# A change to a kernel

A Trainium2 kernel in Tile. Each change is traced through the code before it is run; then its result is given, and at the end why.

## The inputs

From the reference program:

~~~python
D_MODEL = 1024
BATCH = 1
SEQ = 2048
DEPTH = 1
GRID_W = 64
CTX_LEN = 256
D_MIX = D_MODEL
RET_DIM = 64
RET_WIDTH = D_MIX // 2
RET_HEADS = RET_WIDTH // RET_DIM
RWKV_DIM = 64
RWKV_WIDTH = D_MIX - RET_WIDTH
RWKV_HEADS = RWKV_WIDTH // RWKV_DIM
DECAY_LORA = 64
ICLR_LORA = 64
GATE_LORA = 128
CHUNK = 128
CONV_W = 3
N_EXPERTS = 16
EC_CAPACITY = 2
D_EXPERT = D_MODEL
ROPE_BASE = 10000.0
NORM_EPS = 1e-6
RWKV_GN_EPS = 64e-5
RET_COLS = 5 * RET_WIDTH
RWKV_SPLITS = (RWKV_WIDTH, RWKV_WIDTH, RWKV_WIDTH, DECAY_LORA, DECAY_LORA, ICLR_LORA, GATE_LORA, GATE_LORA)
RWKV_COLS = sum(RWKV_SPLITS)
D_IN = RET_COLS + RWKV_COLS
kernel_name = 'hybrid_retention_rwkv7_ecmoe_dit_layer'
_drawn_inputs = setup_inputs
def setup_inputs(seed: int = 0) -> dict:
    key = jax.random.key(seed)
    ks = jax.random.split(key, 24)
    nrm = lambda k, shape, s: s * jax.random.normal(k, shape, jnp.float32)
    L, D, W, E, F = DEPTH, D_MODEL, RWKV_WIDTH, N_EXPERTS, D_EXPERT
    return {
        'x': nrm(ks[0], (BATCH, SEQ, D), 1.0),
        'c': nrm(ks[1], (BATCH, D), 1.0),
        'ctx': nrm(ks[2], (BATCH, CTX_LEN, D), 1.0),
        'c_ctx': nrm(ks[3], (D,), 1.0),
        'w_mod': nrm(ks[4], (L, D, 6 * D), 0.5 * D ** -0.5),
        'b_mod': nrm(ks[5], (L, 6 * D), 0.02),
        'norm_gains': 1.0 + nrm(ks[6], (L, 4, D), 0.1),
        'w_in': nrm(ks[7], (L, D, D_IN), D ** -0.5),
        'rwkv_conv': jnp.array([0.3, 1.0, 0.3], jnp.float32)[None, :, None] + nrm(ks[8], (L, CONV_W, RWKV_COLS), 0.05),
        'rwkv_w0': jnp.linspace(-6.0, -1.0, W, dtype=jnp.float32) + nrm(ks[9], (L, 2, W), 0.1),
        'rwkv_w2': nrm(ks[10], (L, 2, DECAY_LORA, W), 0.5 * DECAY_LORA ** -0.5),
        'rwkv_a0': nrm(ks[11], (L, W), 0.1),
        'rwkv_a2': nrm(ks[12], (L, ICLR_LORA, W), 0.5 * ICLR_LORA ** -0.5),
        'rwkv_g2': nrm(ks[13], (L, 2, GATE_LORA, W), GATE_LORA ** -0.5),
        'rwkv_k_k': 0.85 + nrm(ks[14], (L, W), 0.05),
        'rwkv_k_a': 1.0 + nrm(ks[15], (L, W), 0.05),
        'rwkv_r_k': nrm(ks[16], (L, W), 0.1),
        'rwkv_lnx_w': 1.0 + nrm(ks[17], (L, W), 0.1),
        'rwkv_lnx_b': nrm(ks[18], (L, W), 0.02),
        'w_out': nrm(ks[19], (L, D_MIX, D), D_MIX ** -0.5),
        'w_router': nrm(ks[20], (L, D, E), D ** -0.5),
        'w_gate': nrm(ks[21], (L, E, D, F), D ** -0.5),
        'w_up': nrm(ks[22], (L, E, D, F), D ** -0.5),
        'w_down': nrm(ks[23], (L, E, F, D), F ** -0.5),
    }
def setup_inputs(seed=0):
    import zlib
    import numpy as np
    out = dict(_drawn_inputs(seed))
    spreads = {}
    factors = {'rwkv_lnx_b': 6.423}
    for name, (base, spread) in spreads.items():
        noise = np.random.default_rng([zlib.crc32(name.encode()), seed]).standard_normal(out[name].shape)
        drawn = base * np.exp(spread * noise) if base else spread * noise
        out[name] = __import__('jax').numpy.asarray(drawn.astype(out[name].dtype))
    for name, factor in factors.items():
        out[name] = (out[name] * factor).astype(out[name].dtype)
    return out
~~~

## The kernel

This version passes the check below. Parts that the changes do not touch are left out, as marked.

~~~python
from contextlib import ExitStack
import numpy as np
import concourse.bass as bass
import concourse.tile as tile
from concourse import mybir
from concourse._compat import with_exitstack
F32 = mybir.dt.float32
F32R = mybir.dt.float32r
BF16 = mybir.dt.bfloat16
I32 = mybir.dt.int32
AF = mybir.ActivationFunctionType
OP = mybir.AluOpType
AX = mybir.AxisListType
PSUM = bass.MemoryType.PSUM
D = 1024
T = 2048
TC = 256
HD = 64
W = 512
KT = 8
# ... lines 21 to 27 left out
def constants():
# ... lines 29 to 47 left out
    half = np.stack([(p % 32) < 16, (p % 32) >= 16], 1).astype(f)
# ... lines 49 to 61 left out
    same = p[:, None] // 8 == p[None, :] // 8
# ... lines 63 to 69 left out
def body(ctx: ExitStack, tc, a, out, scratch, stop=None, only=None):
    nc = tc.nc
    g = K()
    consts = ctx.enter_context(tc.tile_pool(name="consts", bufs=1))
    ident = consts.tile([128, 128], F32, name="ident")
# ... lines 75 to 89 left out
    g.r, g.nkk, g.b, g.km = (scratch(n, [4, 128, NTOK]) for n in ("s_r", "s_nkk", "s_b", "s_km"))
    g.sf, g.sb = (scratch(n, [4, 128, NTOK]) for n in ("s_sf", "s_sb"))
# ... lines 92 to 96 left out
    g.rb = scratch("s_rb", [T // 128, 128, 256])
# ... lines 98 to 104 left out
    def columns_phase():
        with ExitStack() as es:
# ... lines 107 to 109 left out
            u.wp = es.enter_context(tc.tile_pool(name="uw", bufs=2))
            u.pps = pps = es.enter_context(tc.tile_pool(name="up", bufs=1, space=PSUM))
# ... lines 112 to 124 left out
            for j in range(2):
                wm.append(pool.tile([128, KT, 256], F32, name="wm", bufs=2))
# ... lines 127 to 133 left out
            cv = a["rwkv_conv"].rearrange("l t n -> (l t) n")
# ... lines 135 to 154 left out
            def turned(tiles, n, k):
                pt = pps.tile([128, 512], F32, name="ht", bufs=2)
# ... lines 157 to 160 left out
                h = one.tile([128, 512], F32, name="hh", bufs=2)
# ... lines 162 to 178 left out
            def tiles_of(s, t0, m):
                src = ctx_d if s else x_d
                return [normed(src, 128, [(0, src[t0 + j:t0 + j + 128, :])]) for j in range(0, m, 128)]
            def new():
                return (big.tile([128, KT, WIDTH], F32R, name="hi"), big.tile([128, KT, WIDTH], F32R, name="lo"))
# ... lines 184 to 194 left out
            def store(s, t0, m, c, hi, lo):
# ... lines 196 to 210 left out
            pt = pps.tile([128, 512], F32, name="pz", bufs=2)
# ... lines 212 to 225 left out
            pt = pps.tile([128, 512], F32, name="pz", bufs=2)
            for j in range(8):
                if j >= 2:
                    wm.append(pool.tile([128, KT, 256], F32, name="wm", bufs=2))
# ... lines 230 to 238 left out
            pr = pps.tile([128, 512], F32, name="pz", bufs=2)
# ... lines 240 to 259 left out
            u.tp = es.enter_context(tc.tile_pool(name="ut", bufs=1))
# ... lines 261 to 264 left out
            for i, segs in enumerate(PARTS):
# ... lines 266 to 271 left out
                nxt = []
# ... lines 273 to 277 left out
    def mod_rows(u, pieces):
        for j in pieces:
            cols = slice(2048 + 256 * j, 2048 + 256 * j + 256)
            acc = u.tp.tile([128, 256], F32, name="macc")
            for k in range(KT):
# ... lines 283 to 288 left out
                else:
                    nc.vector.scalar_tensor_tensor(acc, w, u.csk[:, k, 0:1], acc, op0=OP.mult, op1=OP.add)
# ... lines 291 to 298 left out
    def u_cols(u, hi, lo, pieces, between):
        wp, tp, pps, lnb = u.wp, u.tp, u.pps, u.lnb
# ... lines 301 to 304 left out
        def weights(*cols):
            h = wp.tile([128, KT, 256], F32R, name="whi")
            l = wp.tile([128, KT, 256], F32R, name="wlo")
            n = sum(m for _, m in cols)
            for k in range(0, KT, 2):
# ... lines 310 to 314 left out
                nc.scalar.copy(out=h[:, k:k + 2, :n], in_=raw[:, :, :n])
                nc.vector.tensor_sub(l[:, k:k + 2, :n], raw[:, :, :n], h[:, k:k + 2, :n].bitcast(F32))
            return h, l
        def col_of(s, t0):
            return T + t0 if s else t0
        base_p = tp
        def conv(w, wc, m, pi, prow, dst):
            h, l = w
            s, t0, n, c0 = pieces[pi]
            for o in range(0, n, 256):
                ps = pps.tile([128, 258], F32, name="pu", bufs=3)
                cs_ = slice(c0 + o, c0 + o + 258)
                for k in range(KT):
                    for j, (x, y) in enumerate(((h, hi), (l, hi), (h, lo))):
# ... lines 329 to 331 left out
                d = dst[:m, o:o + 256]
# ... lines 333 to 335 left out
                nc.vector.scalar_tensor_tensor(t2[:m], ps[:m, 0:256], w_[0], t1[:m], op0=OP.mult, op1=OP.add)
                nc.vector.scalar_tensor_tensor(d, ps[:m, 2:258], w_[2], t2[:m], op0=OP.mult, op1=OP.add)
        iclr = tp.tile([128, 4, 768], F32, name="iclr")
        sub = ExitStack()
        tp = sub.enter_context(tc.tile_pool(name="ul", bufs=1, reuse_waits="tile"))
        lw = tp.tile([128, 2, W], F32, name="lw")
# ... lines 342 to 344 left out
        g2 = tp.tile([128, 2, W], F32, name="g2")
        nc.sync.dma_start(out=g2, in_=a["rwkv_g2"].rearrange("l t r n -> r (l t) n"))
        wt = weights((RET + 1536, 128), (RET + 1664, 64))
        for pi, (s, t0, n, _) in enumerate(pieces):
# ... lines 349 to 353 left out
            for hp in range(4):
                cs_ = slice(128 * hp, 128 * hp + 128)
                for d, dst in enumerate((g.sf, g.sb)):
                    ps = pps.tile([128, 512], F32, name="pz", bufs=2)
                    nc.tensor.matmul(ps[:, :n], lw[64 * d:64 * d + 64, 0, cs_], tw[64 * d:64 * d + 64, :n],
                                     start=True, stop=True)
                    sg = tp.tile([128, 512], F32, name="sg", bufs=3)
                    nc.scalar.activation(sg[:, :n], ps[:, :n], AF.Sigmoid,
                                         bias=prm[:, P_W0 + 4 * d + hp:P_W0 + 4 * d + hp + 1])
                    c = col_of(s, t0)
                    nc.scalar.dma_start(out=dst[hp, :, c:c + n], in_=sg[:, :n])
                ps = pps.tile([128, 512], F32, name="pz", bufs=2)
# ... lines 366 to 369 left out
        for pi, (s, t0, n, _) in enumerate(pieces):
            if s:
                continue
            for d in range(2):
                sg = tp.tile([128, 512], F32, name="sg", bufs=3)
                conv(wt, 128 * d, 128, pi, 14 + d, sg)
                nc.scalar.activation(sg[:, :n], sg[:, :n], AF.Sigmoid)
                for j in range(0, n, 128):
                    ps = pps.tile([128, 512], F32, name="pz", bufs=2)
                    nc.tensor.matmul(ps, sg[:, j:j + 128], g2[:, d, :], start=True, stop=True)
                    gt = tp.tile([128, 512], F32, name="gt", bufs=2)
                    nc.scalar.copy(out=gt, in_=ps)
                    nc.scalar.dma_start(out=g.g[d, t0 + j:t0 + j + 128, :], in_=gt)
        sub.close()
        sub = ExitStack()
        tp = sub.enter_context(tc.tile_pool(name="uk", bufs=1, reuse_waits="tile"))
# ... lines 386 to 388 left out
        for bi in range(0, 12, 2):
            if bi == 6:
                between()
            wt = weights(*[(RET + base[nm] + 128 * hp, 128) for nm, hp in blocks[bi:bi + 2]])
            for j in range(2):
                nm, hp = blocks[bi + j]
                if nm == "k":
                    kms[hp] = tp.tile([128, 768], F32, name="km")
                    rks[hp] = tp.tile([128, 768], F32, name="rk")
                for pi, (s, t0, n, _) in enumerate(pieces):
                    if nm == "r" and s:
                        continue
                    c = col_of(s, t0)
                    cv = tp.tile([128, 512], F32, name="cv", bufs=2)
                    conv(wt, 128 * j, 128, pi, base[nm] // 128 + hp, cv)
                    km = kms[hp][:, offs[pi]:offs[pi] + n]
                    if nm == "k":
                        k_piece(u, cv[:, :n], iclr[:, hp, offs[pi]:offs[pi] + n], km, hp, c, n, tp, pps)
                    elif nm == "r":
                        nc.sync.dma_start(out=g.r[hp, :, c:c + n], in_=cv[:, :n])
                        nc.vector.scalar_tensor_tensor(rks[hp][:, offs[pi]:offs[pi] + n], cv[:, :n],
                                                       prm[:, P_RK + hp:P_RK + hp + 1], km, op0=OP.mult, op1=OP.mult)
                    else:
                        hcols = slice(128 * hp, 128 * hp + 128)
                        major = lambda x: x.rearrange("(i p) c -> p i c", p=128)
                        ps = pps.tile([128, 4, 128], F32, name="pz", bufs=2)
                        for i in range(n // 128):
                            nc.tensor.matmul(ps[:, i, :], cv[:, 128 * i:128 * i + 128], centre, start=True, stop=True)
                        vt = tp.tile([128, 4, 128], F32, name="gt", bufs=2)
                        nc.scalar.copy(out=vt[:, :n // 128], in_=ps[:, :n // 128])
# ... lines 419 to 421 left out
                        ps = pps.tile([128, 512], F32, name="pz", bufs=2)
                        nc.tensor.matmul(ps[:, :n], blk, rks[hp][:, offs[pi]:offs[pi] + n], start=True, stop=True)
                        nc.vector.tensor_mul(cv[:, :n], ps[:, :n], cv[:, :n])
                        ps = pps.tile([128, 4, 128], F32, name="pz", bufs=2)
                        for i in range(n // 128):
                            nc.tensor.transpose(ps[:, i, :], cv[:, 128 * i:128 * i + 128], ident)
                        bt = tp.tile([128, 4, 128], F32, name="gt", bufs=2)
                        nc.vector.tensor_add(bt[:, :n // 128], ps[:, :n // 128],
                                             lnb[:, None, hcols].to_broadcast([128, n // 128, 128]))
                        nc.scalar.dma_start(out=major(g.bon[c:c + n, hcols]), in_=bt[:, :n // 128])
        sub.close()
    def k_piece(u, k, ic, km, hp, c, n, tp, pps):
        sq = tp.tile([128, 512], F32, name="sq", bufs=2)
        nc.scalar.activation(sq[:, :n], k, AF.Square, scale=prm[:, P_KK + hp:P_KK + hp + 1])
        ps = pps.tile([128, 512], F32, name="pz", bufs=2)
        nc.tensor.matmul(ps[:, :n], blk, sq[:, :n], start=True, stop=True)
        rn = tp.tile([128, 512], F32, name="rn", bufs=2)
        nc.scalar.activation(rn[:, :n], ps[:, :n], AF.Sqrt)
        nc.vector.tensor_scalar(rn[:, :n], rn[:, :n], 1e-12, None, op0=OP.max)
        nc.vector.reciprocal(rn[:, :n], rn[:, :n])
        nk = tp.tile([128, 512], F32, name="nk", bufs=2)
        nc.vector.scalar_tensor_tensor(nk[:, :n], k, u.nk_k[:, hp:hp + 1], rn[:, :n], op0=OP.mult, op1=OP.mult)
        nc.sync.dma_start(out=g.nkk[hp, :, c:c + n], in_=nk[:, :n])
        b = tp.tile([128, 512], F32, name="b", bufs=2)
        nc.vector.scalar_tensor_tensor(b[:, :n], nk[:, :n], -1.0, ic, op0=OP.mult, op1=OP.mult)
        nc.sync.dma_start(out=g.b[hp, :, c:c + n], in_=b[:, :n])
        t = tp.tile([128, 512], F32, name="sq", bufs=2)
        nc.vector.tensor_scalar(t[:, :n], ic, prm[:, P_KA + hp:P_KA + hp + 1], u.ka1[:, hp:hp + 1],
                                op0=OP.mult, op1=OP.add)
        nc.gpsimd.tensor_mul(km, t[:, :n], k)
        nc.sync.dma_start(out=g.km[hp, :, c:c + n], in_=km)
    if not only:
        columns_phase()
    if stop == "u":
        return
    C = 64
    NB = 256
    g.y = scratch("s_y", [2, T, W])
# ... lines 460 to 476 stand in the diff
            nc.gpsimd.memset(Dn, 0.0)
            nc.gpsimd.memset(Dt, 0.0)
            pc = pps.tile([128, 3, 2, 4, C], F32, name="pC", bufs=1)
            columns = ret_columns(es)
# ... lines 481 to 486 stand in the diff
            class Job:
# ... lines 488 to 549 stand in the diff
                    for q in range(2):
                        for b2 in range(2):
                            r0 = 64 * q + 32 * b2
                            src = ab[r0:r0 + 32, q].rearrange("p m h (y z t) -> p t y z (m h)", y=2, z=2)[:, :, b2]
                            nc.vector.transpose(out=xp[r0:r0 + 32].rearrange("p t j -> p (t j)"), in_=self.rev(src))
                    ma = one.tile([128, 16, 16], F32, name="ma")
                    rj = (lambda x: x[:, :, ::-1]) if d else (lambda x: x)
                    nc.vector.tensor_scalar(ma, rj(xp[:, :, 0:16]), half[:, 0:1], None, op0=OP.mult)
                    nc.vector.scalar_tensor_tensor(ma, rj(xp[:, :, 16:32]), half[:, 1:2], ma, op0=OP.mult, op1=OP.add)
# ... lines 559 to 565 stand in the diff
                                             dm[:, j:j + 1, 0:j + 1].to_broadcast(sh))
                        nc.gpsimd.tensor_add(dm[:, j + 1:16, 0:j + 1], dm[:, j + 1:16, 0:j + 1], tv)
# ... lines 568 to 691 stand in the diff
                    if i == 0:
                        t0, col = T, T
                        y0 = None
                    else:
# ... lines 696 to 717 stand in the diff
        pps = es.enter_context(tc.tile_pool(name="rps", bufs=1, space=PSUM))
        wv = w_in.rearrange("(k p) n -> p k n", p=128)
        rs = pool.tile([128, 20], F32, name="rs", bufs=1)
        nc.sync.dma_start(out=rs, in_=a["c_ret_small"])
        kdec = rs[:, 0:16].rearrange("p (d h) -> p d h", d=2)
        cdec = rs[:, 16:20, None].to_broadcast([128, 4, HD])
        H = [slice(0, 64), slice(64, 128)]
        hc = lambda h: slice(64 * h, 64 * h + 64)
        h8 = lambda x: x.rearrange("p (h e) -> p h e", e=HD)
        back = None
        def states(i, k, v, S):
            kx = pool.tile([128, W], F32, name="rt", bufs=1)
            for d, x in enumerate((kx, k)):
                nc.gpsimd.tensor_mul(h8(x), h8(k), kdec[:, d, :, None].to_broadcast([128, 8, HD]))
            yield
            ps = pps.tile([128, 2, 4, HD], F32, name="pr", bufs=1)
            for d in range(2):
                for h in range(8):
                    mm(ps[H[h % 2], d, h // 2, :], (kx, k)[d][:, hc(h)], v[:, hc(h)], start=True, stop=True)
            f = pool.tile([128, W], F32, name="ru")[:, 0:256]
            nc.scalar.copy(out=f.rearrange("p (s e) -> p s e", e=HD), in_=ps[:, 0])
            nc.sync.dma_start(out=g.kvf[i], in_=f)
            n = pool.tile([128, 4, HD], F32, name="rsb")
            if S is None:
                nc.vector.tensor_copy(n, ps[:, 1])
            else:
                nc.gpsimd.tensor_mul(n, S, cdec)
                nc.vector.tensor_add(n, n, ps[:, 1])
            if 1 <= i <= 16:
                nc.sync.dma_start(out=g.rb[i - 1], in_=n.rearrange("p s e -> p (s e)"))
            return n
        for j, kind in enumerate("qkvgg"):
            wh, wl = [], []
            for k in range(KT):
                raw = pool.tile([128, W], F32, name="rwr", bufs=2)
                nc.sync.dma_start(out=raw, in_=wv[:, k, W * j:W * j + W])
                wh.append(wp.tile([128, W], F32R, name="rwh"))
                wl.append(wp.tile([128, W], F32R, name="rwl"))
                nc.scalar.copy(out=wh[k], in_=raw)
                nc.vector.tensor_sub(wl[k], raw, wh[k].bitcast(F32))
            for i in range(17 if kind in "kv" else 15, -1, -1):
# ... lines 759 to 764 left out
                if kind == "v":
                    kt = pool.tile([128, W], F32, name="rkt", bufs=1)
                    nc.sync.dma_start(out=kt, in_=g.ret[128 * i:128 * i + 128, W:2 * W])
                ps = pps.tile([128, W], F32, name="pr", bufs=1)
                for k in range(KT):
                    for z, (x, y) in enumerate(((0, wh), (0, wl), (1, wh))):
                        mm(ps, h[:, x, k, :], y[k], start=(k == 0 and z == 0), stop=(k == KT - 1 and z == 2))
                        if k < KT - 1 or z < 2:
                            yield
                u = pool.tile([128, W], F32, name="ru")
                nc.scalar.activation(u, ps, AF.Silu if kind == "g" else AF.Copy)
                if rope is not None:
                    u4 = u.rearrange("p (h z d) -> p h z d", h=8, z=2)
                    t = pool.tile([128, W], F32, name="rt", bufs=1)
                    t4 = t.rearrange("p (h z d) -> p h z d", h=8, z=2)
                    for z in range(2):
                        nc.vector.tensor_mul(t4[:, :, z, :], u4[:, :, 1 - z, :],
                                             rope[:, None, 64 + 32 * z:96 + 32 * z].to_broadcast([128, 8, 32]))
                    nc.vector.tensor_mul(h8(u), h8(u), rope[:, None, 0:64].to_broadcast([128, 8, HD]))
                    nc.gpsimd.tensor_add(u, u, t)
                nc.sync.dma_start(out=g.ret[128 * i:128 * i + 128, W * j:W * j + W], in_=u)
                yield
                if kind == "v":
                    back = yield from states(i, kt, u, back)
                    yield
# ... lines 790 to 795 left out
    late = ctx.enter_context(tc.tile_pool(name="late", bufs=1))
    logits = late.tile([128, NT, 16], F32, name="logits")
    def out_phase():
        with ExitStack() as es:
            one = es.enter_context(tc.tile_pool(name="o1", bufs=1))
            two = es.enter_context(tc.tile_pool(name="o2", bufs=2))
            pps = es.enter_context(tc.tile_pool(name="op", bufs=1, space=PSUM))
            H = [slice(0, 64), slice(64, 128)]
            hc = lambda h: slice(64 * h, 64 * h + 64)
# ... lines 805 to 808 left out
            cdec = cd[:, :, None].to_broadcast([128, 4, HD])
# ... lines 810 to 814 left out
            lnw = one.tile([128, W], F32, name="lnw")
# ... lines 816 to 818 left out
            def weights():
                nc.scalar.dma_start(out=wr, in_=a["w_router"].rearrange("l (k p) e -> p (l k) e", p=128))
                wo = a["w_out"].rearrange("l (k p) n -> p (l k) n", p=128)
                for k in range(KT):
                    raw = one.tile([128, D], F32, name=("xt", "h2", "hT")[k % 3])
                    nc.scalar.dma_start(out=raw, in_=wo[:, k, :])
                    nc.scalar.copy(out=wh[:, k, :], in_=raw)
                    nc.vector.tensor_sub(wl[:, k, :], raw, wh[:, k, :].bitcast(F32))
                for i, (name, src) in enumerate((("gt", g.mod[0:1, :]), ("sh2", g.mod[1:2, :]), ("sc2", g.mod[2:3, :]))):
                    nc.scalar.dma_start(out=rows[name], in_=bcast(src, D))
# ... lines 829 to 833 left out
                nc.vector.scalar_tensor_tensor(rows["sc2"], rows["sc2"], 1.0, gain, op0=OP.add, op1=OP.mult)
# ... lines 835 to 838 left out
            def head_norm(x, eps):
                sq = one.tile([128, 2, W], F32, name="sq")
                nc.scalar.activation(sq, x, AF.Square)
                ss = two.tile([128, 16], F32, name="ss")
                nc.vector.tensor_reduce(ss, h16(sq), axis=AX.X, op=OP.add)
                rstd(ss, 1.0 / HD, eps)
                nc.vector.tensor_mul(h16(x), h16(x), ss[:, :, None].to_broadcast([128, 16, HD]))
            def advance(S, i):
                f = two.tile([128, 4, HD], F32, name="kvf")
# ... lines 848 to 855 left out
            class Chunk:
                def __init__(self, i):
                    self.i, self.r = i, slice(128 * i, 128 * i + 128)
                def turns(self):
                    u = one.tile([128, 2 * W], F32, name="qk")
                    nc.sync.dma_start(out=u, in_=g.ret[self.r, 0:2 * W])
                    self.T = []
                    for j, n in enumerate(("qT", "kT")):
                        ps = pps.tile([128, 4, 128], F32, name="pt", bufs=2)
                        for s in range(4):
                            turn(ps[:, s, :], u[:, W * j + 128 * s:W * j + 128 * s + 128], ident)
                        t = one.tile([128, 4, 128], F32, name=n)
                        nc.scalar.copy(out=t, in_=ps)
                        self.T.append(t)
                def scores(self):
                    qT, kT = self.T
                    self.qds = two.tile([128, 2, 4, 128], F32, name="qds")
                    nc.gpsimd.tensor_mul(self.qds.rearrange("p d s t -> p d (s t)"),
                                         qT.rearrange("p s t -> p (s t)")[:, None, :].to_broadcast([128, 2, 512]), qd)
                    self.sm = []
                    for hh in range(2):
                        ps = pps.tile([128, 4, 128], F32, name="pt", bufs=2)
                        for s in range(4):
                            mm(ps[:, s, :], kT[H[hh], s, :], qT[H[hh], s, :], start=True, stop=True)
                        self.sm.append(one.tile([128, 2, 4, 128], F32, name="sm", bufs=4))
                        nc.vector.tensor_mul(self.sm[hh], ps[:, None].to_broadcast([128, 2, 4, 128]), rm[:, :, hh])
                def loads(self):
                    r = self.r
                    u = two.tile([128, 3 * W], F32, name="vg")
                    nc.sync.dma_start(out=u, in_=g.ret[r, 2 * W:])
                    Sb = two.tile([128, 4, HD], F32, name="Sb")
                    nc.sync.dma_start(out=Sb.rearrange("p s e -> p (s e)"), in_=g.rb[self.i])
                    ys = two.tile([128, 2, W], F32, name="ys")
                    nc.sync.dma_start(out=ys, in_=g.y[:, r, :].rearrange("d p c -> p d c"))
                    bon = one.tile([128, W], F32, name="bon", bufs=2)
                    nc.sync.dma_start(out=bon, in_=g.bon[r, :])
                    gs = one.tile([128, 2, W], F32, name="gs")
                    nc.sync.dma_start(out=gs, in_=g.g[:, r, :].rearrange("d p c -> p d c"))
                    yr = one.tile([128, 2, W], F32, name="yr")
                    self.yr = yr
                    self.parts = (u, Sb, ys, bon, gs)
# ... lines 897 to 899 left out
                    py = pps.tile([128, 2, 512], F32, name="py", bufs=1)
# ... lines 901 to 1006 left out
    E_ = 16
    CAP = 256
    def moe_phase():
        with ExitStack() as es:
# ... lines 1011 to 1014 left out
            with tc.tile_pool(name="tk", bufs=1) as one, tc.tile_pool(name="tkp", bufs=1, space=PSUM) as pps:
# ... lines 1016 to 1031 left out
                row = one.tile([16, T], F32, name="row")
# ... lines 1033 to 1077 left out
                cum = one.tile([128, 256], F32, name="tcum")
# ... lines 1079 to 1094 left out
    def experts(es, aux, pos, slots):
        wp = es.enter_context(tc.tile_pool(name="ew", bufs=4))
        hp_ = es.enter_context(tc.tile_pool(name="eh", bufs=5))
        two = es.enter_context(tc.tile_pool(name="e2", bufs=2))
        pps = es.enter_context(tc.tile_pool(name="ep", bufs=1, space=PSUM))
# ... lines 1100 to 1151 left out
        for e in range(E_):
            hh = two.tile([128, KT, CAP], F32R, name="hh", bufs=1)
            hl = two.tile([128, KT, CAP], F32R, name="hl", bufs=1)
            for j in range(4):
                wg = split(gate_w[:, e, :, 256 * j:256 * j + 256], (KT, 256))
                wu = split(up_w[:, e, :, 256 * j:256 * j + 256], (KT, 256))
                for i in range(2):
# ... lines 1159 to 1162 left out
                    sg = two.tile([128, CAP], F32, name="sg")
# ... lines 1164 to 1171 left out
            nxt = choose(e + 1) if e + 1 < E_ else None
# ... lines 1173 to 1191 left out
    def final():
        with tc.tile_pool(name="fp", bufs=4) as pool, tc.tile_pool(name="f1", bufs=1) as one:
# ... lines 1194 to 1238 left out
~~~

## The check

Each version is built for the chip and then run in the instruction-level simulator with its race detector on. The run must end, and the outputs must be finite and agree with the reference within bounds. A version can fail by a data race, a semaphore race, a deadlock, NaN or inf, wrong values, a read of memory that it has not written, or a refusal by the build. The simulator fills memory that was never written with NaN and refuses most reads of bytes that still belong to an earlier tile. Tile gives a tile its slot at its first write; tiles of one tag take their slots in the order in which the code first writes them, while other ready work may be reordered; a deadlock over slots is found when the kernel is built.

## Change 1, to the kernel above

~~~diff
--- before.py
+++ after.py
@@ -460,17 +460,17 @@
     def in_order(op):
         return lambda *args, **kw: tc.keep_in_program_order(op(*args, **kw))
     mm, turn = in_order(nc.tensor.matmul), in_order(nc.tensor.transpose)
+    SLOTS = 14
     def rwkv():
         with ExitStack() as es:
             one = es.enter_context(tc.tile_pool(name="s1", bufs=1))
-            two = es.enter_context(tc.tile_pool(name="s2", bufs=2))
             pps = es.enter_context(tc.tile_pool(name="sp", bufs=1, space=PSUM))
             sc = one.tile([128, 642], F32, name="scan")
             nc.sync.dma_start(out=sc, in_=a["c_scan"])
             masks = [sc[:, 0:128], sc[:, 128:256]]
             offs = [sc[:, 256:320], sc[:, 320:384]]
             half, eye = sc[:, 384:386], sc[:, 386:642]
-            start = one.tile([128, 512], F32, name="start")
+            start = one.tile([128, 512], BF16, name="start")
             nc.vector.memset(start, 1.0)
             nc.vector.memset(start.rearrange("p (n t) -> p n t", t=C)[:, :, 0:1], 0.0)
             Dn, Dt = (one.tile([128, 16, 64], F32, name=n) for n in ("D", "Dt"))
@@ -481,6 +481,7 @@
             Z = [None, None]
             H = [slice(0, 64), slice(64, 128)]
             hc = lambda h: slice(64 * h, 64 * h + 64)
+            v16 = lambda x: x.rearrange("p (n t) -> p n t", t=C)
             def fill(n):
                 for _ in range(n):
                     next(columns, None)
@@ -488,62 +489,67 @@
                 def __init__(self, d, col, rows, store, is_ctx, last):
                     self.d, self.col, self.rows, self.store, self.ctx, self.last = d, col, rows, store, is_ctx, last
                     self.rev = (lambda x: x[:, ::-1]) if d else (lambda x: x)
-                def decays(self):
-                    d, col, rev = self.d, self.col, self.rev
-                    e_all, e_before, e_end = ((slice(0, 64), slice(1, 65), 0) if d else
-                                              (slice(1, 65), slice(0, 64), 64))
+                    self.o2 = (1, 0) if d else (0, 1)
+                def loads(self):
+                    d, col = self.d, self.col
                     def load(src, x):
                         nc.sync.dma_start(out=x.rearrange("p (h t) -> p h t", h=4),
                                           in_=src[:, :, col:col + NB].rearrange("h p t -> p h t"))
                         return x
-                    def new(name):
-                        return one.tile([128, 1024], F32, name=name)
-                    sg = load((g.sf, g.sb)[d], new("ls"))
-                    ar = two.tile([128, 2, 1024], F32, name="ar")
-                    load(g.nkk, ar[:, 0])
-                    b, km = load(g.b, new("lb")), load(g.km, new("lk"))
+                    self.cum = load((g.sf, g.sb)[d], one.tile([128, 1024], F32, name="cum"))
+                    self.ar = one.tile([128, 2, 1024], F32, name="ar", bufs=3)
+                    load(g.nkk, self.ar[:, 0])
                     if not self.ctx:
-                        load(g.r, ar[:, 1])
-                    cum = new("cum")
+                        load(g.r, self.ar[:, 1])
+                    self.bk = one.tile([128, 8, 4, C], F32, name="bk")
+                    for z in range(2):
+                        for src, o in ((g.b, 3 * z), (g.km, 1 + z)):
+                            for m in range(2):
+                                t0 = col + 128 * m + 64 * z
+                                nc.sync.dma_start(out=self.bk[:, m:8:2, o, :],
+                                                  in_=src[:, :, t0:t0 + C].rearrange("h p t -> p h t"))
+                def decays(self):
+                    d, rev, cum, ar, bk = self.d, self.rev, self.cum, self.ar, self.bk
+                    e_all, e_before, e_end = ((slice(0, 64), slice(1, 65), 0) if d else
+                                              (slice(1, 65), slice(0, 64), 64))
                     for i in range(2):
                         h5 = slice(512 * i, 512 * i + 512)
-                        nc.vector.tensor_tensor_scan(rev(cum[:, h5]), start, rev(sg[:, h5]), 0.0, OP.mult, OP.add)
+                        nc.vector.tensor_tensor_scan(rev(cum[:, h5]), start, rev(cum[:, h5]), 0.0, OP.mult, OP.add)
                     e = one.tile([128, 16, 65], F32, name="e")
                     nc.vector.memset(e[:, :, 64 - e_end:65 - e_end], 1.0)
-                    cv = cum.rearrange("p (n t) -> p n t", t=C)
+                    cv = v16(cum)
                     nc.scalar.activation(e[:, :, e_all], cv, AF.Exp, scale=-DECAY_RATE)
                     nc.scalar.activation(cv, cv, AF.Exp, scale=DECAY_RATE)
-                    self.w = two.tile([128, 4, 4], F32, name="w")
+                    self.w = one.tile([128, 4, 4], F32, name="w", bufs=3)
                     nc.vector.tensor_copy(self.w.rearrange("p s c -> p (s c)"), e[:, :, e_end])
-                    v16 = lambda x: x.rearrange("p (n t) -> p n t", t=C)
                     nc.vector.tensor_mul(v16(ar[:, 0]), v16(ar[:, 0]), e[:, :, e_before])
+                    v4 = lambda x: x.rearrange("p (n z t) -> p n z t", z=2, t=C)
+                    x = bk[:, :, 0:4:3, :]
+                    nc.vector.tensor_mul(x, x, v4(cum))
+                    x = bk[:, :, 1:3, :]
+                    nc.gpsimd.tensor_mul(x, x, v4(cum))
                     if not self.ctx:
                         nc.gpsimd.tensor_mul(v16(ar[:, 1]), v16(ar[:, 1]), e[:, :, e_all])
                     self.r = ar[:, 1].rearrange("p (s c t) -> p s c t", c=4, t=C)
                     self.av = ar.rearrange("p z (s c t) -> p s c z t", c=4, t=C)
-                    bk = one.tile([128, 8, 4, C], F32, name="bk")
-                    v4 = lambda x: x.rearrange("p (n z t) -> p n z t", z=2, t=C)
-                    e34 = v4(cum)
-                    nc.vector.tensor_mul(bk[:, :, 0:4:3, :], v4(b), e34)
-                    nc.gpsimd.tensor_mul(bk[:, :, 1:3, :], v4(km), e34)
                     self.bkv = bk.rearrange("p (s m) (q y) t -> p s m q (y t)", m=2, q=2)
-                def products(self, n):
                     self.ab = one.tile([128, 2, 2, 8, C], F32, name="ab")
-                    self.rb = two.tile([128, 2, 2, 8, C], F32, name="rb")
+                    self.rb = {}
+                def product(self, m, q):
                     mask = masks[self.d]
                     nz = 1 if self.ctx else 2
-                    for q in range(2):
-                        for m in range(2):
-                            ps = [pps.tile([128, 4, 128], F32, name="pA", bufs=2) for _ in range(2)]
-                            for s in range(4):
-                                for hh in range(2):
-                                    mm(ps[hh][:, s, 0:64 * nz], self.bkv[H[hh], s, m, q, :],
-                                       self.av[H[hh], s, 2 * m + q, 0:nz, :], start=True, stop=True)
-                            for z, dst in ((0, self.ab), (1, self.rb))[:nz]:
-                                for hh in range(2):
-                                    nc.vector.tensor_mul(dst[:, q, m, hh:8:2, :], ps[hh][:, :, 64 * z:64 * z + 64],
-                                                         mask[:, None, 64 * z:64 * z + 64].to_broadcast([128, 4, 64]))
-                            fill(n)
+                    if not self.ctx:
+                        self.rb[m, q] = one.tile([128, 8, C], F32, name="rb", bufs=9)
+                    ps = [pps.tile([128, 4, 128], F32, name="pA", bufs=2) for _ in range(2)]
+                    for s in range(4):
+                        for hh in range(2):
+                            mm(ps[hh][:, s, 0:64 * nz], self.bkv[H[hh], s, m, q, :],
+                               self.av[H[hh], s, 2 * m + q, 0:nz, :], start=True, stop=True)
+                    for z in range(nz):
+                        for hh in range(2):
+                            o = self.rb[m, q][:, hh:8:2, :] if z else self.ab[:, q, m, hh:8:2, :]
+                            nc.vector.tensor_mul(o, ps[hh][:, :, 64 * z:64 * z + 64],
+                                                 mask[:, None, 64 * z:64 * z + 64].to_broadcast([128, 4, 64]))
                 def diagonal(self):
                     d, ab = self.d, self.ab
                     xp = one.tile([128, 16, 32], F32, name="xp")
@@ -559,7 +565,7 @@
                     self.dm = dm = one.tile([128, 16, 16], F32, name="dm")
                     nc.gpsimd.tensor_copy(dm, eye.rearrange("p (t j) -> p t j", j=16))
                     for j in range(15):
-                        tmp = one.tile([128, 256], F32, name="dtmp", bufs=2)
+                        tmp = one.tile([128, 256], F32, name="dtmp")
                         tv = tmp[:, 0:(15 - j) * (j + 1)].rearrange("p (t c) -> p t c", c=j + 1)
                         sh = [128, 15 - j, j + 1]
                         nc.gpsimd.tensor_mul(tv, ma[:, j + 1:16, j:j + 1].to_broadcast(sh),
@@ -568,124 +574,126 @@
                     for q in range(2):
                         x = ab[H[q], q].rearrange("p m h t -> p (m h) t")
                         nc.gpsimd.tensor_mul(x, x, offs[d][H[q], None, :].to_broadcast([64, 16, 64]))
-                def spread(self):
-                    dx = one.tile([128, 2, 16, 16], F32, name="dx")
-                    for i in range(2):
-                        nc.vector.tensor_scalar(dx[:, i], self.dm, half[:, i:i + 1], None, op0=OP.mult)
-                    for dst, view in ((Dn, "p z t j -> p j z t"), (Dt, "p z t j -> p t z j")):
-                        for q in range(2):
-                            for b2 in range(2):
-                                r0 = 64 * q + 32 * b2
-                                o = dst[r0:r0 + 32].rearrange("p u (y z t) -> p t y z u", y=2, z=2)[:, :, b2]
-                                i_ = dx[r0:r0 + 32].rearrange(view)
-                                nc.vector.transpose(out=self.rev(o), in_=i_[:, :, :, ::-1] if self.d else i_)
-                def copies(self, n):
-                    self.uv = one.tile([128, 2, 2, W], F32, name="uv")
+                def spread(self, dst):
+                    if dst is Dn:
+                        self.dx = one.tile([128, 2, 16, 16], F32, name="xp")
+                        for i in range(2):
+                            nc.vector.tensor_scalar(self.dx[:, i], self.dm, half[:, i:i + 1], None, op0=OP.mult)
+                    for q in range(2):
+                        for b2 in range(2):
+                            r0 = 64 * q + 32 * b2
+                            o = dst[r0:r0 + 32].rearrange("p u (y z t) -> p t y z u", y=2, z=2)[:, :, b2]
+                            i_ = self.dx[r0:r0 + 32].rearrange("p z t j -> p j z t" if dst is Dn else "p z t j -> p t z j")
+                            nc.vector.transpose(out=self.rev(o), in_=i_[:, :, :, ::-1] if self.d else i_)
+                def values(self):
+                    self.uv = one.tile([128, 2, 2, W], F32, name="uv", bufs=2)
                     for q in range(2):
                         for m in range(2):
                             c = 2 * m + q
                             nc.sync.dma_start(out=self.uv[64 * (1 - q):64 * (1 - q) + 64, q, m, :],
                                               in_=self.rows[64 * c:64 * c + 64, :])
+                    self.bkt = {}
+                def copies_a(self):
                     self.at = one.tile([128, 2, 4, 128], F32, name="at")
                     for m in range(2):
                         ps = pps.tile([128, 4, 128], F32, name="pD", bufs=2)
                         for s in range(4):
                             turn(ps[:, s, :], self.av[:, s, 2 * m:2 * m + 2, 0, :], ident)
                         nc.scalar.copy(out=self.at[:, m], in_=ps)
-                    self.bkt = one.tile([128, 2, 2, 4, 128], F32, name="bkt")
-                    for q in range(2):
+                def copies_b(self, m, q):
+                    t = self.bkt[m, q] = one.tile([128, 4, 128], F32, name="bkt", bufs=7)
+                    ps = pps.tile([128, 4, 128], F32, name="pD", bufs=2)
+                    for s in range(4):
+                        turn(ps[:, s, :], self.bkv[:, s, m, q, :], ident)
+                    nc.scalar.copy(out=t, in_=ps)
+                def solve(self):
+                    ab, uv = self.ab, self.uv
+                    def unit(fn, m):
+                        ps = pps.tile([128, 8, C], F32, name="pD", bufs=2)
+                        for h in range(8):
+                            for q in range(2):
+                                fn(ps[H[q], h, :], q, h)
+                        return ps
+                    f0, qt, y = {}, {}, {}
+                    for m in range(2):
+                        ps = unit(lambda o, q, h: mm(o, ab[H[1 - q], q, m, h, :], uv[H[1 - q], q, m, hc(h)],
+                                                     start=True, stop=True), m)
+                        f0[m] = one.tile([128, 8, C], F32, name="f0", bufs=2)
+                        nc.scalar.copy(out=f0[m], in_=ps)
+                        yield
+                    for m in range(2):
+                        ps = unit(lambda o, q, h: mm(o, ab[H[q], q, m, h, :], Dn[H[q], 8 * m + h, :],
+                                                     start=True, stop=True), m)
+                        qt[m] = one.tile([128, 8, C], F32, name="qt", bufs=2)
+                        nc.scalar.copy(out=qt[m], in_=ps)
+                        yield
+                    for it in range(3):
                         for m in range(2):
-                            fill(n)
-                            ps = pps.tile([128, 4, 128], F32, name="pD", bufs=2)
-                            for s in range(4):
-                                turn(ps[:, s, :], self.bkv[:, s, m, q, :], ident)
-                            nc.scalar.copy(out=self.bkt[:, q, m], in_=ps)
-                def solve(self, n, between):
-                    ab, uv, at = self.ab, self.uv, self.at
-                    def units(fn, evac):
-                        for m in range(2):
-                            ps = pps.tile([128, 8, C], F32, name="pD", bufs=2)
-                            for h in range(8):
-                                for q in range(2):
-                                    fn(ps, q, m, h)
-                            evac(ps, m)
-                            fill(n)
-                    f0 = one.tile([128, 16, C], F32, name="f0")
-                    units(lambda ps, q, m, h: mm(ps[H[q], h, :], ab[H[1 - q], q, m, h, :], uv[H[1 - q], q, m, hc(h)],
-                                                 start=True, stop=True),
-                          lambda ps, m: nc.scalar.copy(out=f0[:, 8 * m:8 * m + 8, :], in_=ps))
-                    qt = one.tile([128, 16, C], F32, name="qt")
-                    units(lambda ps, q, m, h: mm(ps[H[q], h, :], ab[H[q], q, m, h, :], Dn[H[q], 8 * m + h, :],
-                                                 start=True, stop=True),
-                          lambda ps, m: nc.scalar.copy(out=qt[:, 8 * m:8 * m + 8, :], in_=ps))
-                    between()
-                    y = Dt
-                    for it in range(3):
-                        yn = one.tile([128, 16, C], F32, name="hy", bufs=2)
-                        units(lambda ps, q, m, h: mm(ps[H[q], h, :], qt[H[q], 8 * m + h, :], y[H[q], 8 * m + h, :],
-                                                     start=True, stop=True),
-                              lambda ps, m: nc.vector.tensor_add(yn[:, 8 * m:8 * m + 8, :], ps,
-                                                                 Dt[:, 8 * m:8 * m + 8, :]))
-                        y = yn
-                    def put_u(ps, m):
+                            if not it:
+                                y[m] = one.tile([128, 8, C], F32, name="hy", bufs=2)
+                            x = y[m] if it else Dt[:, 8 * m:8 * m + 8, :]
+                            ps = unit(lambda o, q, h: mm(o, qt[m][H[q], h, :], x[H[q], h, :], start=True, stop=True), m)
+                            nc.vector.tensor_add(y[m], ps, Dt[:, 8 * m:8 * m + 8, :])
+                            yield
+                    for m in range(2):
+                        ps = unit(lambda o, q, h: mm(o, y[m][H[q], h, :], f0[m][H[q], h, :], start=True, stop=True), m)
                         for q in range(2):
                             nc.scalar.copy(out=uv[H[q], q, m, :], in_=ps[H[q]].rearrange("p h t -> p (h t)"))
-                    units(lambda ps, q, m, h: mm(ps[H[q], h, :], y[H[q], 8 * m + h, :], f0[H[q], 8 * m + h, :],
-                                                 start=True, stop=True), put_u)
-                    self.pt = one.tile([128, 4, 4, C], F32, name="ptt")
-                    for q in range(2):
+                        yield
+                    self.pt = {}
+                    for m in self.o2:
                         ps = pps.tile([128, 2, 4, C], F32, name="pD", bufs=2)
-                        for m in range(2):
+                        for q in range(2):
                             for s in range(4):
                                 for hh in range(2):
-                                    mm(ps[H[hh], m, s, :], at[H[q], m, s, 64 * hh:64 * hh + 64],
-                                       y[H[q], 8 * m + 2 * s + hh, :], start=True, stop=True)
-                        nc.scalar.copy(out=self.pt[:, q:4:2], in_=ps)
-                        fill(n)
-                def chain(self, n):
+                                    mm(ps[H[hh], q, s, :], self.at[H[q], m, s, 64 * hh:64 * hh + 64],
+                                       y[m][H[q], 2 * s + hh, :], start=True, stop=True)
+                        self.pt[m] = one.tile([128, 2, 4, C], F32, name="ptt", bufs=3)
+                        nc.scalar.copy(out=self.pt[m], in_=ps)
+                        yield
+                def chain(self):
                     d, uv = self.d, self.uv
                     by_hh = lambda x: x.rearrange("p (s h t) -> p h s t", h=2, t=C)
                     pus, pys, pz = (pc[:, 0, 0], pc[:, 1, 0]), (pc[:, 1, 1], pc[:, 2, 0]), pc[:, 0, 1]
-                    o2 = (1, 0) if d else (0, 1)
-                    for m in o2:
-                        for q in o2:
+                    for m in self.o2:
+                        for q in self.o2:
                             c = 2 * m + q
                             z = Z[d]
                             if z is not None:
                                 for h in range(8):
                                     s, hh = h // 2, h % 2
-                                    mm(pus[hh][H[q], s, :], self.pt[H[hh], c, s, :], z[H[hh], s, :],
+                                    mm(pus[hh][H[q], s, :], self.pt[m][H[hh], q, s, :], z[H[hh], s, :],
                                        start=True, stop=True)
                                 for hh in range(2):
                                     x = by_hh(uv[H[q], q, m, :])[:, hh]
                                     nc.vector.tensor_add(x, pus[hh][H[q]], x)
-                                fill(n)
+                            yield
                             if not (self.last and c == (0 if d else 3)):
                                 for h in range(8):
                                     s, hh = h // 2, h % 2
-                                    mm(pz[H[hh], s, :], self.bkt[:, q, m, s, 64 * hh:64 * hh + 64],
+                                    mm(pz[H[hh], s, :], self.bkt[m, q][:, s, 64 * hh:64 * hh + 64],
                                        uv[:, q, m, hc(h)], start=True, stop=True)
-                                zn = one.tile([128, 4, C], F32, name=f"z{d}", bufs=3)
+                                zn = one.tile([128, 4, C], F32, name=f"z{d}", bufs=2)
                                 wb = self.w[:, :, c:c + 1].to_broadcast([128, 4, C])
                                 if z is None:
                                     nc.vector.tensor_mul(zn, pz, wb)
                                 else:
-                                    zt = one.tile([128, 4, C], F32, name="zt", bufs=2)
-                                    nc.vector.tensor_add(zt, pz, z)
-                                    nc.vector.tensor_mul(zn, zt, wb)
+                                    nc.vector.tensor_add(zn, pz, z)
+                                    nc.vector.tensor_mul(zn, zn, wb)
                                 Z[d] = zn
+                            yield
                             if not self.ctx:
                                 for h in range(8):
                                     s, hh = h // 2, h % 2
                                     o = pys[hh][H[q], s, :]
                                     mm(o, self.r[H[hh], s, c, :], z[H[hh], s, :], start=True, stop=False)
-                                    mm(o, self.rb[:, q, m, h, :], uv[:, q, m, hc(h)], start=False, stop=True)
-                            fill(n if not self.ctx else n + 4)
-                        if not self.ctx:
-                            yo = one.tile([128, W], F32, name="yo", bufs=2)
-                            for hh in range(2):
-                                nc.scalar.copy(out=by_hh(yo)[:, hh], in_=pys[hh])
-                            nc.sync.dma_start(out=self.store[128 * m:128 * m + 128, :], in_=yo)
+                                    mm(o, self.rb[m, q][:, h, :], uv[:, q, m, hc(h)], start=False, stop=True)
+                                if q == self.o2[1]:
+                                    yo = one.tile([128, W], F32, name="yo", bufs=2)
+                                    for hh in range(2):
+                                        nc.scalar.copy(out=by_hh(yo)[:, hh], in_=pys[hh])
+                                    nc.sync.dma_start(out=self.store[128 * m:128 * m + 128, :], in_=yo)
+                            yield
             jobs = []
             for i in range(9):
                 for d in range(2):
@@ -696,22 +704,53 @@
                         t0 = col = NB * (8 - i) if d else NB * (i - 1)
                         y0 = g.y[d, t0:t0 + NB, :]
                     jobs.append(Job(d, col, g.v[t0:t0 + NB, :], y0, i == 0, i == 8))
-            fill(24)
-            jobs[0].decays()
-            jobs[0].products(0)
-            jobs[0].diagonal()
+            def ahead(job):
+                r = {AT_DECAY: [job.decays], AT_DIAG: [job.diagonal]}
+                for i, (m, q) in enumerate((m, q) for m in job.o2 for q in job.o2):
+                    r.setdefault(AT_PROD + i, []).append(lambda m=m, q=q: job.product(m, q))
+                return r
+            rate = [0.0]
+            def fill_slot(x):
+                rate[0] += x
+                n = int(rate[0])
+                rate[0] -= n
+                fill(n)
+            fill(F_START)
+            jobs[0].loads()
+            first = ahead(jobs[0])
+            for i in sorted(first):
+                for f in first[i]:
+                    f()
+                fill(F_START)
+            chain = iter(())
             for j, job in enumerate(jobs):
                 nxt = jobs[j + 1] if j + 1 < len(jobs) else None
-                job.spread()
-                job.copies(F_COPY)
-                job.solve(F_SOLVE, nxt.decays if nxt else (lambda: None))
-                if nxt:
-                    nxt.products(F_PROD)
-                    nxt.diagonal()
-                job.chain(F_CHAIN)
+                side = ahead(nxt) if nxt else {}
+                job.values()
+                solve = job.solve()
+                for i in range(SLOTS):
+                    next(chain, None)
+                    if i == 0:
+                        job.spread(Dn)
+                        job.copies_a()
+                    if i == 1:
+                        job.spread(Dt)
+                    fill_slot(F_SLOT * F_CUT)
+                    next(solve)
+                    fill_slot(F_SLOT * (1 - F_CUT))
+                    if 1 <= i <= 4:
+                        job.copies_b(job.o2[(i - 1) // 2], job.o2[(i - 1) % 2])
+                    if i == 4 and nxt:
+                        nxt.loads()
+                    for f in side.get(i, []):
+                        f()
+                chain = job.chain()
+            for _ in chain:
+                fill(F_END)
             for _ in columns:
                 pass
-    F_COPY, F_SOLVE, F_PROD, F_CHAIN = 3, 4, 5, 4
+    AT_DECAY, AT_PROD, AT_DIAG = 5, 7, 11
+    F_START, F_SLOT, F_CUT, F_END = 12, 7.6, 0.5, 8
     def ret_columns(es):
         wp = es.enter_context(tc.tile_pool(name="rw", bufs=KT))
         pool = es.enter_context(tc.tile_pool(name="rp", bufs=2))
~~~

### Trace

**1. Hunks.**
- `start` turns BF16; pool `two` goes; `v16` and `SLOTS = 14` appear.
- `loads` is split out: `cum` (1 buf, scanned in place), `ar` (3), `bk` (1, filled by DMA).
- `products` becomes `product(m, q)` with `rb` (9).
- `dtmp` drops to 1 buf; `dx` moves under tag `xp`; `spread` is split in two.
- `values`, `copies_a`, `copies_b` use `uv` (2), `at` (1), `bkt` (7).
- `solve` is a generator with `f0`, `qt`, `hy` (2 each) and `ptt` (3), the last now one tile per m.
- `chain` is a generator; `z0`/`z1` drop to 2 bufs and `zt` is gone.
- The driver interleaves chain j-1, solve j and the preparation of j+1.

**2. Does `bk` still hold the same data?** Before, flat index n = 2h+m and z gave `b` in o = 0, 3 and `km` in o = 1, 2. Now `(g.b, 3 * z), (g.km, 1 + z)` writes `bk[:, m:8:2, o, :]` from `t0 = col + 128 * m + 64 * z`. For z=0, m=1: rows n = 1,3,5,7, o = 0 and 1, time col+128. The mapping agrees, and the 8 DMAs cover 2x4x4 = 32 blocks of 64, the whole tile. Shapes are [128,4,64] on both sides.

**3. Decays.** The scan reads and writes `rev(cum[:, h5])`, same order and same elements, so element k is read before it is replaced. `start` holds only 0 and 1, exact in BF16, and VectorE computes in FP32. The two Exp operations follow, with `e` taken before `cv` is overwritten. `bk` is multiplied by `v4(cum)` after the second Exp. Values are unchanged.

**4. Yield counts.** `solve`: f0 2, qt 2, three iterations 6, put-u 2, pt 2, so 14. `next(solve)` has no default and runs 14 times: no StopIteration. `chain`: 3 yields for each of 4 chunks, so 12; the 13th `next` ends it, within 14.

**5. Can the chain lag behind slot reuse?** Chunk n does its u part at slot 3n, z part at 3n+1 and output at 3n+2.
- `rb`: products come at slots 7 to 10. At slot 7, job j holds 4, job j-1 holds chunks 2 and 3, and the new tile makes 7 of 9. At slot 10: 4 + 1 + 4 = 9. That just fits, and chunk 3's read at slot 11 needs nothing from a tenth tile.
- `bkt`: at slot 4, four new plus chunks 2 and 3 (z parts at 7 and 10) make 6 of 7.
- `ar`, `w`: j-1, j and j+1 make 3 of 3.
- `uv`: j-1 and j make 2 of 2.
- `ptt`: written at slots 12 and 13; the last read of the older pair is at slot 9.
- `z`: the old z is read at 3n+2, and the next `zn` is written at 3n+4, so 2 suffice.

No cycle appears in these.

**6. Single-buffer tags.** `bk` of j is last read by `copies_b` at slot 4, written just above `nxt.loads()`. `ab` of j is last read at solve step 3; j+1 first writes at slot 7. `Dn` is written at slot 0 and read at 2 and 3; `Dt` is written at slot 1 and read at 4 to 9. `dx` (2x16x16 = 512 floats) matches `xp` in size; its last read is at slot 1 and the next `xp` comes at slot 11. `at` is written at slot 0 and read at 12 and 13. `dm` is read at slot 0 and rewritten at 11. Each reader precedes the next first write.

**7. Space.** Per partition, the changed tags sum to roughly 124 KiB before and 126 KiB after. Growth is near 2 KiB; the full total cannot be formed because lines of `consts` and the column pool are out of view.

**8. Units inside `solve`.** For f0, the output is `ps[H[q], h, :]` and the operands start at H[1-q]. Row half and output half change together, so two row halves never write the same quadrants of this bank. For qt, `hy` and put-u, rows H[q] write output H[q]; likewise separate. In `y[m]`, the second iteration overwrites the tile its own matmuls read, but the add needs their `ps`; the read comes first.

**9. The pt unit, row tiles.** Old form: `for q`: a fresh `ps`, then `mm(ps[H[hh], m, s, :], at[H[q], ...]`. One bank received only rows H[q]. New form: `for m in self.o2:` a fresh `ps = pps.tile([128, 2, 4, C]...)`, then `for q in range(2)` with `mm(ps[H[hh], q, s, :], self.at[H[q], m, s, ...], y[m][H[q], ...])`.

The tile is 2x4x64x4 = 2048 bytes, one bank. First trips: q=0, s=0, hh=0 takes rows 0-63 and outputs to partitions 0-63; hh=1 outputs to 64-127. Last of q=0: s=3, hh=0 then hh=1, rows 0-63. Next: q=1, s=0, hh=0, rows 64-127, output partitions 0-63 of the same bank. So different row tiles write the same bank and the same quadrants, 64 columns each.

**10. Is anything between them?** All are `mm`, kept in program order on TensorE. No evacuation, full-row matmul or semaphore lies between the q=0 and q=1 groups; the only copy follows both. The Trainium skill's tensor engine page says matmuls in different row groups run concurrently, with starts about 4 ns apart. Its PSUM page says two TensorE writes from different row tiles of one tiling mode into one bank and quadrant collide, with an error from 4 fp32 columns up, and that software must order them. Queue order alone therefore does not separate these. The has_written bits are not the trouble, since each output is a single `start=True` matmul.

**11. Do other places mix rows in one bank?** `product` keeps `ps[hh]` per row half. In `chain`, `pus[hh]` and `pys[hh]` sit in different banks for hh = 0 and 1. `pus[1]` and `pys[0]` share bank 1, but the VectorE add that consumes `pus` feeds `uv`, and outside the final chunk the full-row `pz` matmuls read that result first. Within one m, chunk n's `pys` and the next `pus` write different halves `H[q]`; after the second q the ScalarE copies read `pys`, and Tile makes the next `pus` wait for them. Only the pt unit puts both halves back to back in one bank and quadrant.

**12. PSUM count.** pA 2, pD 2, pC 3, pr 1: 8 banks, as before.

**13. Weighing.** Data mapping, slot rotation and generator counts hold. The one fault found is the pt unit, met in job 0 at slot 12 and in every job after. It would appear as a PSUM bank conflict between unordered TensorE writes, provided the race detector models row tiles. A space refusal remains a lesser possibility. The forecast is a data race.

Verdict before the run: it fails with a data race (chance of passing: 35 in 100).

### Result

The version failed with a data race.

~~~text
PsumBankConflict: PSUM bank conflict (core 0): PE WRITE(pD_8467) and the earlier PE WRITE(pD_8467) both use PSUM bank 5, partitions 0-31, and nothing orders them: the earlier instruction is PE instruction #4311 and engine PE is only synchronized with PE instructions through #4278. PSUM collision: two Tensor Engine matmuls from different row tiles (stationary operands at SBUF partitions 0 and 64, tiling mode 64x64) write the same PSUM bank quadrant (partitions 0-63 and 0-63) without ordering. The PE array runs different row tiles of one tiling mode concurrently; on trn2 this is NRT error 1004 (PSUM_COLLISION) at 4 or more fp32 columns per matmul and silently wrong sums at 1-2 columns.
Prior Instruction I-8474 :  PE Matmult out=[dt.float32@pD_8467_set+192:[[512, 64], [1, 64]]] in=[dt.float32@hy_8083_set+384:[[512, 64], [1, 64]], dt.float32@at_7922_set+384:[[1024, 64], [1, 64]]] start_tensor_calc=True stop_tensor_calc=True tile_size=(64, 64) tile_position=(0, 0) 
Current Instruction I-8476 :  PE Matmult out=[dt.float32@pD_8467_set+256:[[512, 64], [1, 64]]] in=[dt.float32@hy_8083_set+32768:[[512, 64], [1, 64]], dt.float32@at_7922_set+65536:[[1024, 64], [1, 64]]] start_tensor_calc=True stop_tensor_calc=True tile_size=(64, 64) tile_position=(64, 0) 
~~~

## Trying a fix

Step 9 found this fault. I-8474 is q=0, s=3, hh=0 at offset +192; I-8476 is q=1, s=0, hh=0 at +256, both in `pD_8467`. The repair must give each q its own `ps`; `ptt` can stay per m.

~~~diff
--- before.py
+++ after.py
@@ -643,12 +643,12 @@
                     self.pt = {}
                     for m in self.o2:
-                        ps = pps.tile([128, 2, 4, C], F32, name="pD", bufs=2)
+                        self.pt[m] = one.tile([128, 2, 4, C], F32, name="ptt", bufs=3)
                         for q in range(2):
+                            ps = pps.tile([128, 4, C], F32, name="pD", bufs=2)
                             for s in range(4):
                                 for hh in range(2):
-                                    mm(ps[H[hh], q, s, :], self.at[H[q], m, s, 64 * hh:64 * hh + 64],
+                                    mm(ps[H[hh], s, :], self.at[H[q], m, s, 64 * hh:64 * hh + 64],
                                        y[m][H[q], 2 * s + hh, :], start=True, stop=True)
-                        self.pt[m] = one.tile([128, 2, 4, C], F32, name="ptt", bufs=3)
-                        nc.scalar.copy(out=self.pt[m], in_=ps)
+                            nc.scalar.copy(out=self.pt[m][:, q], in_=ps)
                         yield
                 def chain(self):
~~~

Each `ps` now receives rows H[q] only, and two live tiles never share a bank; a reused `pD` slot waits for its ScalarE copy. The unit still yields twice, so 14 steps remain, and `ptt` keeps its size and three slots. PSUM stays at 8 banks. The build already placed every slot. The remaining risk is a fault in the later non-context jobs, which the stopped run may not have reached. A pass is likely. Chance of passing: 85 in 100.

The patched version passed the check.

The pass confirms that a `pD` tile per q removes the conflict, and that the later jobs run clean in the check (the patched version was not run on a chip). It cures the fault: the two row halves use different banks, and each reuse waits for the copy. The patch gives up the single copy per m, which becomes two; the change otherwise stands. No other printed unit needs mending. The try said that the repair must give each q its own `ps`; that is one repair and not the only one, since a wait of TensorE on the q=0 writes before the q=1 group would order them too.

## Why change 1 failed

The rule is in the message and in the Trainium skill's PSUM page: different row tiles of one tiling mode run concurrently, and software must order their writes to one bank and quadrant. Before the change, a fresh `pD` tile per q kept each bank to rows `H[q]`. The fault is real on a chip: the page measured error 1004 at 4 or more columns, and there are 64 here (this kernel on a chip: not run).

The trace in hindsight. The forecast was right, for the right cause; steps 9 and 10 decided it. Recounted: 14 yields in `solve`, 12 in `chain`, 9 `rb` tiles at slot 10, 6 `bkt` tiles at slot 4, 8 banks, and a growth of 2112 bytes. Step 7 had no full total because lines are left out; the patched version, with the same tags and buffer counts, settles that space suffices. Step 11 left open the final chunk, which has no `pz` matmuls. There Tile itself makes the `pys[0]` matmuls wait for the VectorE add that reads `pus[1]`, since both touch one bank of `pc`; the patched version keeps that code and passed.

To carry over. When a loop over the operands' start partitions is moved inside a PSUM tile's lifetime, list for each bank and quadrant the row tile of every matmul that writes it. If the row tile changes within one tiling mode with no semaphore wait that covers the earlier writes and no explicit drain between, program order on TensorE does not separate the writes.
